# A change to a kernel

A Trainium2 kernel in Tile. Each change is traced through the code before it is run; then its result is given, and at the end why.

## The inputs

From the reference program:

~~~python
D_MODEL = 1024
BATCH = 1
SEQ = 512
DEPTH = 2
CHUNK = 64
PLE_DIM = 256
D_POOL = D_MODEL // 2
D_CONV = D_MODEL - D_POOL
POOL_WINDOWS = (2, 4, 8, 16)
POOL_GROUP = D_POOL // len(POOL_WINDOWS)
CONV_KERNEL = 31
HEAD_DIM = 64
N_HEADS = D_MODEL // HEAD_DIM
LEFT_CHUNKS = 8
BAND = (LEFT_CHUNKS + 1) * CHUNK
MAX_REL_DIST = 256
D_FF = ((8 * D_MODEL // 3) + 127) // 128 * 128
FFN_CONV_KERNEL = 3
N_EVEN = (DEPTH + 1) // 2
N_ODD = DEPTH // 2
DEEPNORM_ALPHA = (2 * DEPTH) ** 0.25
DEEPNORM_BETA = (8 * DEPTH) ** -0.25
LN_EPS = 1e-5
NEG_INF = -1e30
kernel_name = "hybrid_pool_conv_chunkattn_encoder"
_drawn_inputs = setup_inputs
def setup_inputs(seed: int = 0) -> dict:
    key = jax.random.key(seed)
    ks = jax.random.split(key, 32)
    f32 = jnp.float32
    def nrm(k, shape, scale):
        return jax.random.normal(k, shape, f32) * scale
    d_in_even = D_POOL + 2 * D_CONV
    return {
        "x": nrm(ks[0], (BATCH, SEQ, D_MODEL), 1.0),
        "p": nrm(ks[1], (DEPTH, BATCH, SEQ, PLE_DIM), 1.0),
        "mix_w_in": nrm(ks[2], (N_EVEN, D_MODEL, d_in_even), D_MODEL ** -0.5),
        "pool_w": nrm(ks[3], (N_EVEN, len(POOL_WINDOWS), POOL_GROUP, POOL_GROUP), POOL_GROUP ** -0.5),
        "pool_scale": 1.0 + nrm(ks[4], (N_EVEN, D_POOL), 0.1),
        "conv_dw_w": nrm(ks[5], (N_EVEN, CONV_KERNEL, D_CONV), CONV_KERNEL ** -0.5),
        "conv_dw_b": nrm(ks[6], (N_EVEN, D_CONV), 0.02),
        "conv_ln_g": 1.0 + nrm(ks[7], (N_EVEN, D_CONV), 0.02),
        "conv_ln_b": nrm(ks[8], (N_EVEN, D_CONV), 0.02),
        "mix_w_out": nrm(ks[9], (N_EVEN, D_MODEL, D_MODEL), D_MODEL ** -0.5 * DEEPNORM_BETA),
        "attn_w_qkv": nrm(ks[10], (N_ODD, D_MODEL, 3 * D_MODEL), D_MODEL ** -0.5),
        "attn_rel_bias": nrm(ks[11], (N_ODD, N_HEADS, 2 * MAX_REL_DIST + 1), 0.5),
        "attn_w_o": nrm(ks[12], (N_ODD, D_MODEL, D_MODEL), D_MODEL ** -0.5 * DEEPNORM_BETA),
        "ln_mix_g": 1.0 + nrm(ks[13], (DEPTH, D_MODEL), 0.02),
        "ln_mix_b": nrm(ks[14], (DEPTH, D_MODEL), 0.02),
        "ffn_w_up": nrm(ks[15], (DEPTH, D_MODEL, 2 * D_FF), D_MODEL ** -0.5),
        "ffn_dw_w": nrm(ks[16], (DEPTH, FFN_CONV_KERNEL, D_FF), FFN_CONV_KERNEL ** -0.5),
        "ffn_dw_b": nrm(ks[17], (DEPTH, D_FF), 0.02),
        "ffn_w_down": nrm(ks[18], (DEPTH, D_FF, D_MODEL), D_FF ** -0.5 * DEEPNORM_BETA),
        "ple_w_proj": nrm(ks[19], (DEPTH, PLE_DIM, D_MODEL), PLE_DIM ** -0.5),
        "ple_w_gate": nrm(ks[20], (DEPTH, D_MODEL, D_MODEL), D_MODEL ** -0.5),
        "ple_b_gate": nrm(ks[21], (DEPTH, D_MODEL), 0.02),
        "ln_ffn_g": 1.0 + nrm(ks[22], (DEPTH, D_MODEL), 0.02),
        "ln_ffn_b": nrm(ks[23], (DEPTH, D_MODEL), 0.02),
    }
def setup_inputs(seed=0):
    import zlib
    import numpy as np
    out = dict(_drawn_inputs(seed))
    spreads = {}
    factors = {'pool_scale': 2.896,
     'conv_dw_b': 8.0,
     'conv_ln_g': 8.0,
     'conv_ln_b': 8.0,
     'attn_rel_bias': 2.87,
     'ffn_dw_b': 8.0,
     'ple_b_gate': 8.0}
    for name, (base, spread) in spreads.items():
        noise = np.random.default_rng([zlib.crc32(name.encode()), seed]).standard_normal(out[name].shape)
        drawn = base * np.exp(spread * noise) if base else spread * noise
        out[name] = __import__('jax').numpy.asarray(drawn.astype(out[name].dtype))
    for name, factor in factors.items():
        out[name] = (out[name] * factor).astype(out[name].dtype)
    return out
~~~

## The kernel

This version passes the check below. Parts that the changes do not touch are left out, as marked.

~~~python
from collections import deque
from itertools import chain
import concourse.bass as bass
import concourse.tile as tile
from concourse import mybir
from concourse.masks import make_identity
from concourse._compat import with_exitstack
F32 = mybir.dt.float32
F32R = mybir.dt.float32r
AF = mybir.ActivationFunctionType
ALU = mybir.AluOpType
PSUM = bass.MemoryType.PSUM
P = 128
S = 512
D = 1024
KD = D // P
NT = S // P
DFF = 2816
KF = DFF // P
HD = 64
NH = 16
NP = NH // 2
TAPS = 31
PAD = TAPS - 1
POOL_WINDOWS = (2, 4, 8, 16)
CHUNKS = (6, 8, 8)
NB = 7
NRAW = 3
TICK = (6, 4)
LAG = 2
WARM = 2
NOSYNC = mybir.DependencyInfo(mybir.DependencyClass.NoSync, mybir.DependencyReason.DATA)
ALPHA = 4.0 ** 0.25
EPS = 1e-5
NEG = -1e30
C_DW = 0
C_DWB = C_DW + 4 * TAPS
C_CG = C_DWB + 4
C_CB = C_CG + 4
C_PS = C_CB + 4
C_FW = C_PS + 4
C_FB = C_FW + 2 * KF * 3
C_RC = C_FB + 2 * KF
C_N = C_RC + 16 * len(POOL_WINDOWS)
@with_exitstack
def trunk(ctx, tc, x, xt, pt, cols, w_in, w_pool, w_mo, w_qk, w_v, w_o, relb, rows, w_up, w_dn, w_pp, w_pg, out):
    nc = tc.nc
    vec, act, pool, pe = nc.vector, nc.scalar, nc.gpsimd, nc.tensor
    const = ctx.enter_context(tc.tile_pool(name="const", bufs=1))
    bcp = ctx.enter_context(tc.tile_pool(name="bcp", bufs=1))
    big = ctx.enter_context(tc.tile_pool(name="big", bufs=1))
    wp = ctx.enter_context(tc.tile_pool(name="wp", bufs=NB))
    sm = ctx.enter_context(tc.tile_pool(name="sm", bufs=2))
    psp = ctx.enter_context(tc.tile_pool(name="psp", bufs=4, space=PSUM))
    def psa():
        return psp.tile([P, 512], F32, tag="a", name="psa")
    def psb():
        return psp.tile([P, 512], F32, tag="b", name="psb")
    def split_into(hi, lo, src, eng=vec):
        act.copy(hi, src)
        eng.tensor_tensor(lo, src, hi.bitcast(F32), op=ALU.subtract)
    def mm3(o, ah, al, bh, bl, first, last):
        pe.matmul(o, lhsT=ah, rhs=bh, start=first, stop=False)
        pe.matmul(o, lhsT=ah, rhs=bl, start=False, stop=False)
        pe.matmul(o, lhsT=al, rhs=bh, start=False, stop=last)
    mark = [0]
    def pin(engines):
        ins = nc.cur_bb.bb.instructions
        for eng in engines:
            prev = None
            for i in ins[mark[0] :]:
                if i.engine == eng.engine:
                    if prev is not None:
                        tc.add_manual_dep(i, prev.name, NOSYNC, reason="written order")
                    prev = i
        mark[0] = len(ins)
    order = [w_in[u] for u in range(8)] + [w_pp[0], w_pp[1], w_pool] + [w_mo[u] for u in range(8)]
    order += [w_pg[u] for u in range(8)]
    def ffn_order(i):
        f0 = 0
        for nk in CHUNKS:
            order.extend(w_up[i][u] for u in range(2 * f0, 2 * (f0 + nk)))
            for h in range(2):
                u0 = h * (KF // 2) + f0 // 2
                order.extend(w_dn[i][u] for u in range(u0, u0 + nk // 2))
            f0 += nk
    ffn_order(0)
    order += [w_v[u] for u in range(8)] + [w_qk[u] for u in range(2 * NP)] + [w_o[u] for u in range(8)]
    for h in range(2):
        order += [w_pg[8 + 4 * h + u] for u in range(4)] + [w_pp[2 + h]]
    ffn_order(1)
    class Weights:
        def __init__(self):
            self.raw, self.parts = [], []
            self.taken = self.freed = 0
            self.lag, self.auto, self.eng = 0, True, vec
        def piece(self, n, cuts):
            ap = order[n]
            if n == len(self.raw):
                self.raw.append((wp.tile([P, 1024], F32, tag="wraw", name="wraw", bufs=NRAW), ap.shape[-1]))
            c = slice((0, *cuts)[-2], min(cuts[-1], ap.shape[-1]))
            nc.sync.dma_start(self.raw[n][0][:, c], ap[:, c])
        def load(self, n):
            while len(self.raw) < min(n, len(order)):
                self.piece(len(self.raw), (1024,))
        def split(self, cuts=None):
            raw, n = self.raw[len(self.parts)]
            hi = wp.tile([P, 1024], F32R, tag="whi", name="whi")
            lo = wp.tile([P, 1024], F32R, tag="wlo", name="wlo")
            self.parts.append((hi, lo))
            c0 = 0
            for c1 in cuts or (n,):
                split_into(hi[:, c0:c1], lo[:, c0:c1], raw[:, c0:c1], self.eng)
                c0 = c1
                if cuts:
                    yield
        def pump(self, most=NB):
            n = min(len(order), self.freed + NB - self.lag, len(self.parts) + most)
            while len(self.parts) < n:
                self.load(len(self.parts) + NRAW)
                for _ in self.split():
                    pass
            self.load(len(self.parts) + NRAW)
        def take(self):
            self.taken += 1
            while len(self.parts) < self.taken:
                self.pump_one()
            return self.parts[self.taken - 1]
        def pump_one(self):
            assert len(self.parts) < self.freed + NB
            self.load(len(self.parts) + NRAW)
            for _ in self.split():
                pass
        def free(self):
            self.freed += 1
            if self.auto:
                self.pump()
    W = Weights()
    def fm_gen(o, a):
        hi, lo = W.take()
        for k in range(KD):
            c = slice(k * P, k * P + P)
            mm3(o, hi[:, c], lo[:, c], a[0][:, k, :], a[1][:, k, :], k == 0, k == KD - 1)
            if k == KD // 2 - 1:
                yield
        W.free()
    def fm_tile(a):
        o = psa()
        for _ in fm_gen(o, a):
            pass
        return o
    def tm_mm(o, t, unit, kk, a, k0, first, last):
        ts = slice(t * P, (t + 1) * P)
        c = slice(kk * 512, (kk + 1) * 512)
        ah, al = a(k0 + kk)
        mm3(o, ah[:, ts], al[:, ts], unit[0][:, c], unit[1][:, c], first, last)
    def of(pair):
        return lambda k: (pair[0][:, k, :], pair[1][:, k, :])
    def tm_units(o, a, ks, nk):
        unit = None
        for k in ks:
            if k % 2 == 0:
                unit = W.take()
            for t in range(NT):
                tm_mm(o[t], t, unit, k % 2, a, k - k % 2, k == 0, k == nk - 1)
            if k % 2:
                W.free()
            yield
    def tm_first(o, a, nk):
        unit = W.take()
        for t in range(NT):
            for k in range(2):
                tm_mm(o[t], t, unit, k, a, 0, k == 0, k == nk - 1)
            if t == NT - 1:
                W.free()
            if t % 2:
                yield
    def run(gen):
        for _ in gen:
            pass
    class ByToken:
        def __init__(self, a, nk, alloc):
            self.a, self.nk, self.alloc = a, nk, alloc
            self.units, self.o, self.done = None, {}, [0] * NT
        def rest(self, t):
            self.mm(t, range(self.done[t], self.nk))
        def mm(self, t, ks=None):
            if self.units is None:
                self.units = [W.take() for _ in range(self.nk // 2)]
            if t not in self.o:
                self.o[t] = self.alloc()
            for k in range(self.nk) if ks is None else ks:
                self.done[t] = k + 1
                tm_mm(self.o[t], t, self.units[k // 2], k % 2, self.a, k - k % 2, k == 0, k == self.nk - 1)
                if t == NT - 1 and k % 2:
                    W.free()
    def pipeline(acc, pre, tr, mm, ev):
        W.eng = pool
        acc(0)
        acc(1)
        pre(0)
        acc(2)
        pre(1)
        tr(0)
        W.auto = False
        acc(3)
        W.pump(2)
        pre(2)
        W.auto = True
        W.pump()
        tr(1)
        mm(0)
# ... lines 213 to 220 left out
        W.eng = vec
        mm(3)
        ev(3)
    ident = const.tile([P, P], F32, name="ident")
    cst = const.tile([P, C_N], F32, name="cst")
    eps_t = const.tile([P, 1], F32, name="eps_t")
    nhalf = const.tile([P, 1], F32, name="nhalf")
    def col(i):
        return cst[:, i : i + 1]
    r = [const.tile([P, D], F32, name=f"r{t}") for t in range(NT)]
    A0 = (big.tile([P, 8, 512], F32R, name="a0h"), big.tile([P, 8, 512], F32R, name="a0l"))
    wa = big.tile([P, 4, D], F32, tag="a1h", name="wa")
    A1 = [None, big.tile([P, 8, 512], F32R, name="a1l")]
    def bcast_row(i, tag):
        t = bcp.tile([P, D], F32, tag=tag, name=tag)
        nc.sync.dma_start(t, rows[i : i + 1, :].broadcast_to([P, D]))
        return t
    H = (slice(0, 512), slice(512, 1024))
    class Norm:
        def __init__(self, row):
            self.g, self.b = bcast_row(row, "g"), bcast_row(row + 1, "b")
            self.st = [sm.tile([P, 2, 6], F32, tag="st", name="st", bufs=4) for _ in range(NT)]
        def stats(self, t, h):
            vec.bn_stats(self.st[t][:, h, :], r[t][:, H[h]])
        def moments(self, t):
            mv = sm.tile([P, 2], F32, tag="mv", name="mv")
            vec.bn_aggr(mv, self.st[t])
            ve = sm.tile([P, 1], F32, tag="ve", name="ve")
            vec.tensor_scalar(ve, mv[:, 1:2], EPS, None, op0=ALU.add)
            rs = sm.tile([P, 1], F32, tag="rs", name="rs")
            pool.tensor_tensor(rs, ve, nhalf, op=ALU.pow)
            return mv, rs
        def apply(self, t, mv, rs, h):
            c = H[h]
            vec.scalar_tensor_tensor(r[t][:, c], r[t][:, c], mv[:, 0:1], self.g[:, c], op0=ALU.subtract, op1=ALU.mult)
            vec.scalar_tensor_tensor(r[t][:, c], r[t][:, c], rs[:, 0:1], self.b[:, c], op0=ALU.mult, op1=ALU.add)
        def whole(self, t):
            mv, rs = self.moments(t)
            for h in range(2):
                self.apply(t, mv, rs, h)
    def transposed(t, dst):
        for h in range(2):
            p = psa()
            for f in range(4):
                pe.transpose(p[:, f * P : (f + 1) * P], r[t][:, h * 512 + f * P : h * 512 + (f + 1) * P], ident)
            dh = dst[0][:, 4 * h : 4 * h + 4, t * P : (t + 1) * P]
            dl = dst[1][:, 4 * h : 4 * h + 4, t * P : (t + 1) * P]
            split_into(dh, dl, p.rearrange("p (f c) -> p f c", f=4))
    def residual(t, h, o, scale):
        c = H[h]
        if scale:
            vec.scalar_tensor_tensor(r[t][:, c], r[t][:, c], ALPHA, o, op0=ALU.mult, op1=ALU.add)
        else:
            vec.tensor_tensor(r[t][:, c], r[t][:, c], o, op=ALU.add)
    class Gate:
        def __init__(self, h, bg, mp, tag, pp=None, pth=None):
            self.tag = tag
            self.h, self.bg, self.mp, self.pp, self.pth = h, bg, mp, pp, pth
            self.by = ByToken(of(A0), KD, psa)
            self.q, self.u = {}, None
        def mm(self, t):
            self.by.mm(t)
            if self.pp is None:
                if self.u is None:
                    self.u = W.take()
                self.q[t] = psb()
                for k in range(2):
                    tm_mm(self.q[t], t, self.u, k, of(self.pth), 0, k == 0, k == 1)
                if t == NT - 1:
                    W.free()
        def ev(self, t):
            c = H[self.h]
            s = self.mp.tile([P, 512], F32, tag=self.tag, name="gs", bufs=2)
            vec.tensor_tensor(s, self.by.o[t], self.bg[:, c], op=ALU.add)
            act.activation(s, s, AF.Sigmoid)
            q = self.q[t] if self.pp is None else self.pp[t][:, c]
            vec.tensor_tensor(s, s, q, op=ALU.mult)
            residual(t, self.h, s, True)
    def mix_to_gate(norm, by, gates):
        def pre(t):
            residual(t, 1, by.o[t], True)
            norm.stats(t, 1)
            norm.whole(t)
        pipeline(by.rest, pre, lambda t: transposed(t, A0), gates[0].mm, gates[0].ev)
        for t in range(NT):
            gates[1].mm(t)
            if t:
                gates[1].ev(t - 1)
        gates[1].ev(NT - 1)
    def feed_forward(i, nxt):
        with tc.tile_pool(name=f"ffn{i}", bufs=2, reuse_waits="tile") as fp:
            own = (fp.tile([P, 8, 512], F32R, name="hh", bufs=1), fp.tile([P, 8, 512], F32R, name="hl", bufs=1))
            norm = None
            f0 = 0
            for ci, nk in enumerate(CHUNKS):
                hh, hl = own if ci == 1 else A1
                for f in range(nk):
                    ft = f0 + f
                    pg = fm_tile(A0)
                    t = fp.tile([P, S], F32, tag="t", name="t", bufs=2)
# ... lines 321 to 326 left out
                    hr = fp.tile([P, S], F32, tag="hr", name="hr", bufs=2)
# ... lines 328 to 347 left out
                def pre(t):
                    residual(t, 1, by.o[t], False)
                    norm.stats(t, 1)
                    norm.whole(t)
                def final(t):
                    residual(t, 1, by.o[t], False)
                    norm.stats(t, 1)
                    mv, rs = norm.moments(t)
                    for h in range(2):
                        norm.apply(t, mv, rs, h)
                        nc.sync.dma_start(out[t * P : (t + 1) * P, H[h]], r[t][:, H[h]])
                if nxt:
                    pipeline(by.mm, pre, lambda t: transposed(t, A0), nxt.mm, nxt.ev)
                else:
                    for t in range(NT):
                        by.mm(t)
# ... lines 364 to 366 left out
    with tc.tile_pool(name="mix", bufs=1, reuse_waits="tile") as mp:
        xr = [mp.tile([P, D], F32, tag="pp", name="xr", bufs=4) for _ in range(4)]
        cuts = (256, 1024)
        W.piece(0, cuts[:1])
        nc.sync.dma_start(xr[0][:, H[0]], xt[0][:, H[0]])
        W.piece(1, cuts[:1])
        nc.sync.dma_start(xr[0][:, H[1]], xt[0][:, H[1]])
        W.piece(0, cuts)
        W.piece(1, cuts)
        for u in range(1, 4):
            nc.sync.dma_start(xr[u], xt[u])
        nc.sync.dma_start(cst, cols)
        W.load(3)
        vec.memset(eps_t, EPS)
        vec.memset(nhalf, -0.5)
        warm = mp.tile([P, S], F32, tag="sg", name="warm", bufs=2)
        vec.memset(warm, 0.0)
        act.activation(warm[:, :1], warm[:, :1], AF.Sigmoid)
        wps = psb()
        for n in range(WARM):
            pe.matmul(wps, lhsT=warm[:, :P], rhs=warm, start=True, stop=True)
        ones = mp.tile([P, P], F32, name="ones")
        pool.memset(ones, 1.0 / 512.0)
        glus = [mp.tile([P, PAD + S], F32, tag="glu", name="glu", bufs=4) for _ in range(4)]
        for g in glus:
            pool.memset(g[:, :PAD], 0.0)
        make_identity(nc, ident)
        bg, convs, hs = deque(), deque(), []
        def tap(on_pool):
            k, np_, nd, c, glu, h, acc = convs[0]
            w = col(C_DW + c * TAPS + k)
            src = glu[:, k : k + S]
            if on_pool:
                if np_ == 0:
                    act.activation(h, src, AF.Copy, scale=w)
                else:
                    pr = mp.tile([P, S], F32, tag="pr", name="pr", bufs=4)
                    act.activation(pr, src, AF.Copy, scale=w)
                    pool.tensor_tensor(h, h, pr, op=ALU.add)
                np_ += 1
            else:
                if nd == 0:
                    vec.tensor_scalar(acc, src, w, col(C_DWB + c), op0=ALU.mult, op1=ALU.add)
                else:
                    vec.scalar_tensor_tensor(acc, src, w, acc, op0=ALU.mult, op1=ALU.add)
                nd += 1
            convs[0] = (k + 1, np_, nd, c, glu, h, acc)
            if k + 1 == TAPS:
                convs.popleft()
                bg.append(lambda: vec.tensor_tensor(h, h, acc, op=ALU.add))
        def tick(n, m):
            for i in range(max(n, m)):
                if i < m and convs:
                    tap(True)
                if i < n:
                    if bg and (i % 2 == 0 or not convs):
                        bg.popleft()()
                    elif convs:
                        tap(False)
        def conv(c, pv, pg):
            sg = mp.tile([P, S], F32, tag="sg", name="sg", bufs=2)
            act.activation(sg, pg, AF.Sigmoid)
            glu = glus[c]
            vec.tensor_tensor(glu[:, PAD:], pv, sg, op=ALU.mult)
            h = mp.tile([P, S], F32, tag="h", name="h", bufs=4)
            hs.append(h)
            convs.append((0, 0, 0, c, glu, h, psb()))
        NW = len(POOL_WINDOWS)
        bands = mp.tile([P, NW, 256], F32R, name="bands")
        corr = [mp.tile([P, NW, 16], F32R, name=f"corr{e}") for e in range(2)]
        def make_bands():
            for g, win in enumerate(POOL_WINDOWS):
                m = mp.tile([P, 256], F32, tag="pm", name="pm", bufs=2)
                pool.memset(m, 1.0 / win)
                pool.affine_select(m, m, pattern=[[1, 256]], compare_op=ALU.is_ge, fill=0.0, base=0, channel_multiplier=-1)
                pool.affine_select(
                    m, m, pattern=[[-1, 256]], compare_op=ALU.is_ge, fill=0.0, base=win - 1, channel_multiplier=1
                )
                cm = mp.tile([P, 16], F32, tag="pc", name="pc", bufs=2)
                rc = cst[:, C_RC + 16 * g : C_RC + 16 * g + 16]
                vec.scalar_tensor_tensor(cm, rc, 1.0 / win, m[:, :16], op0=ALU.subtract, op1=ALU.mult)
                vec.tensor_scalar(cm, cm, float(win), None, op0=ALU.mult)
                split_into(corr[0][:, g, :], corr[1][:, g, :], cm)
                pool.affine_select(
                    m, m, pattern=[[1, 256]], compare_op=ALU.not_equal, fill=1.0 / win - 1.0, base=0, channel_multiplier=-1
                )
                act.copy(bands[:, g, :], m)
        am = (A1[1][:, 0:4, :], A1[1][:, 4:8, :])
        def group(t):
            ts = slice(t * P, (t + 1) * P)
            o = psa()
            ov = o.rearrange("p (u c) -> p u c", u=4)
            for k in range(KD):
                lhs = xr[k // 2][:, H[k % 2]][:, ts]
                pe.matmul(ov, lhsT=lhs, rhs=wa[:, :, k * P : (k + 1) * P], start=k == 0, stop=k == KD - 1)
            split_into(am[0][:, t, :], am[1][:, t, :], o)
        def window(g):
            o = psa()
            gs = slice(g * P, (g + 1) * P)
            for e in range(2):
                for t in (0, 2, 1, 3):
                    n = min(256, S - t * P)
                    lhs = am[e][:, t, gs]
                    pe.matmul(
                        o[:, t * P : t * P + n], lhsT=lhs, rhs=bands[:, g, :n], start=e == 0 and t == 0, stop=False
                    )
            for n, (e, c) in enumerate(((0, 0), (0, 1), (1, 0))):
                pe.matmul(o[:, :16], lhsT=am[e][:, 0, gs], rhs=corr[c][:, g, :], start=False, stop=n == 2)
            split_into(A1[0][:, g, :], A1[0][:, 4 + g, :], o)
        s0, s1 = W.split(cuts), W.split(cuts)
        o = [psa(), psa()]
        def x_split(k):
            c = H[k % 2]
            split_into(A0[0][:, k, :], A0[1][:, k, :], xr[k // 2][:, c])
        next(s0)
        x_split(0)
        next(s1)
        x_split(1)
        us = [W.take(), W.take()]
        for k in range(KD):
            c = slice(k * P, k * P + P)
            for i in range(2):
                mm3(o[i], us[i][0][:, c], us[i][1][:, c], A0[0][:, k, :], A0[1][:, k, :], k == 0, k == KD - 1)
            if k == 0:
                next(s0)
                next(s1)
            if k + 2 < KD:
                x_split(k + 2)
        W.lag, W.auto = LAG, False
        W.free()
        W.free()
        conv(0, *o)
        tick(4, 3)
        W.pump()
        for c in range(1, 4):
            pv = fm_tile(A0)
            tick(*TICK)
            W.pump()
            pg = fm_tile(A0)
            tick(*TICK)
            W.pump()
            conv(c, pv, pg)
            nc.sync.dma_start(wa[:, c, :], w_in[8 + c])
            if c == 1:
                nc.sync.dma_start(wa[:, 0, :], w_in[8])
        make_bands()
        for t in range(NT):
            nc.sync.dma_start(r[t], x[t * P : (t + 1) * P, :])
        for t in range(NT):
            group(t)
            tick(*TICK)
            W.pump()
        norm = Norm(0)
        pth = [mp.tile([P, 2, S], F32R, name=f"pth{e}") for e in range(2)]
        for k in range(2):
            raw = mp.tile([P, S], F32, tag="pr", name="ptr", bufs=4)
            nc.sync.dma_start(raw, pt[0][:, H[k]])
            split_into(pth[0][:, k, :], pth[1][:, k, :], raw)
        pp = [mp.tile([P, D], F32, tag="pp", name="pp", bufs=4) for _ in range(NT)]
        for h in range(2):
            u = W.take()
            for t in range(NT):
                o = psa()
                for k in range(2):
                    tm_mm(o, t, u, k, of(pth), 0, k == 0, k == 1)
                act.copy(pp[t][:, H[h]], o)
            W.free()
            tick(*TICK)
            W.pump()
            if h == 0:
                A1[0] = big.tile([P, 8, 512], F32R, tag="a1h", name="a1h")
                for g in range(NW):
                    window(g)
        W.auto = True
        while bg or convs:
            tick(2, 1)
        y = A1[:]
        wpl = W.take()
        for g in range(4):
            o = psa()
            gs = slice(g * P, (g + 1) * P)
            mm3(o, wpl[0][:, gs], wpl[1][:, gs], A1[0][:, g, :], A1[0][:, 4 + g, :], True, True)
            yh = y[0][:, g, :]
            act.activation(yh, o, AF.Copy, scale=col(C_PS + g))
            vec.scalar_tensor_tensor(y[1][:, g, :], o, col(C_PS + g), yh.bitcast(F32), op0=ALU.mult, op1=ALU.subtract)
        W.free()
        o = [psb() for _ in range(NT)]
        first = tm_units(o, of(y), range(KD), KD)
        pm = psa()
        for c in range(4):
            pe.matmul(pm, lhsT=ones, rhs=hs[c], start=c == 0, stop=c == 3)
        sqs = []
        for c in range(4):
            vec.tensor_tensor(hs[c], hs[c], pm, op=ALU.subtract)
            sq = mp.tile([P, S], F32, tag="pr", name="sq", bufs=4)
            act.activation(sq, hs[c], AF.Square)
            sqs.append(sq)
        next(first)
        next(first)
        pvr = psa()
        for t in range(NT):
            for c in range(4):
                pe.matmul(pvr[:, t : t + 1], lhsT=sqs[c][:, t * P : (t + 1) * P], rhs=ones[:, 0:1], start=c == 0, stop=c == 3)
        ve = sm.tile([P, NT], F32, tag="nm", name="ve4")
        vec.tensor_scalar(ve, pvr[:, :NT], EPS, None, op0=ALU.add)
        rs = sm.tile([P, NT], F32, tag="rc", name="rs4")
        pool.tensor_tensor(rs, ve, nhalf.broadcast_to([P, NT]), op=ALU.pow)
        next(first)
        dg = mp.tile([P, S], F32, tag="sg", name="dg", bufs=2)
        for t in range(NT):
            vec.tensor_scalar(dg[:, t * P : (t + 1) * P], ident, rs[:, t : t + 1], 512.0, op0=ALU.mult, op1=ALU.mult)
        rstd = psa()
        pe.matmul(rstd, lhsT=ones, rhs=dg, start=True, stop=True)
        next(first)
        for c in range(4):
            vec.tensor_tensor(hs[c], hs[c], rstd, op=ALU.mult)
            yb = mp.tile([P, S], F32, tag="pr", name="yb", bufs=4)
            act.activation(yb, hs[c], AF.Silu, bias=col(C_CB + c), scale=col(C_CG + c))
            split_into(y[0][:, 4 + c, :], y[1][:, 4 + c, :], yb)
        W.lag = 0
        run(first)
        for t in range(NT):
            residual(t, 0, o[t], True)
            norm.stats(t, 0)
        bgate = bcast_row(2, "bg")
        mix_to_gate(norm, ByToken(of(y), KD, psa), [Gate(h, bgate, mp, "sg", pp=pp) for h in range(2)])
    vv = [a.rearrange("p k c -> p (k c)").rearrange("p (t q e d) -> p t q e d", t=NT, q=4, e=4) for a in A1]
    def v_split(h, t, o):
        src = o.rearrange("p (q e d) -> p q e d", q=4, e=2)
        split_into(vv[h][:, t, :, 0:4:3, :], vv[h][:, t, :, 1:3, :], src)
    class V:
        by = ByToken(of(A0), KD, psa)
        mm = by.mm
        def ev(t):
            v_split(0, t, V.by.o[t])
    feed_forward(0, V)
    pin(())
    with tc.tile_pool(name="attn", bufs=1, reuse_waits="tile") as mp:
        o = [psb() for _ in range(NT)]
        run(tm_units(o, of(A0), range(KD), KD))
        for t in range(NT):
            v_split(1, t, o[t])
        qh, ql = ([mp.tile([P, S], F32R, name=f"q{n}{e}") for e in range(2)] for n in "hl")
        own = (slice(0, 64), slice(64, P))
        oth = own[::-1]
        for e in range(2):
            vec.memset(ql[e][oth[e], :].bitcast(F32), 0.0)
        ph, pl = (mp.tile([P, 1408], F32R, name=f"p{n}") for n in "hl")
        for a in (ph, pl):
            vec.memset(a[:, 896:1024].bitcast(F32), 0.0)
        at0 = mp.tile([P, 2, 4, S], F32R, name="at0")
        at1 = A1[0].rearrange("p (a k) c -> p a k c", a=2)
        def at(k):
            a = at0 if k < 4 else at1
            return a[:, 0, k % 4, :], a[:, 1, k % 4, :]
        kks = {}
        def project():
            for p in range(NP):
# ... lines 625 to 627 left out
                kk = kks[p] = [mp.tile([P, S], F32R, tag=f"kk{e}", name="kk", bufs=2) for e in range(2)]
# ... lines 629 to 646 left out
        SO = (0, 128, 384, 768)
        def load_bias(i):
            bt = bts[i] = mp.tile([P, S], F32, tag="bt", name="bt", bufs=2)
            nc.sync.dma_start(bt, relb[i])
            pool.memset(bt[:64, S - 64 :], NEG)
        def scores(i):
            p, e = divmod(i, 2)
            kk, bt = kks[p][e], bts[i]
            mx = sm.tile([P, NT], F32, tag="mx", name="mx")
            s = mp.tile([P, 1280], F32, tag="s", name="s", bufs=2)
# ... lines 657 to 666 left out
            nm = sm.tile([P, NT], F32, tag="nm", name="nm")
            vec.tensor_scalar(nm, mx, -1.0, None, op0=ALU.mult)
            ss[i] = (s, nm)
        def exps(i):
            s, nm = ss[i]
            sums = sm.tile([P, NT], F32, tag="sums", name="sums")
            for b in (3, 2, 1, 0):
                c = slice(SO[b], SO[b] + P * (b + 1))
                act.activation(s[:, c], s[:, c], AF.Exp, bias=nm[:, b : b + 1], accum_out=sums[:, b : b + 1])
            rc = sm.tile([P, NT], F32, tag="rc", name="rc")
            vec.reciprocal(rc, sums)
            for b in (3, 2, 1, 0):
                n = P * (b + 1)
                c = slice(SO[b], SO[b] + n)
                pool.tensor_tensor(s[:, c], s[:, c], rc[:, b : b + 1].broadcast_to([P, n]), op=ALU.mult)
        PO = (0, 512, 1152, 1024)
        def probs(i):
            s, _ = ss.pop(i)
            for js in ((0,), (1,), (3, 2)):
                bank = psb()
                n = 0
                for j in js:
                    for b in range(j, NT):
                        pe.transpose(bank[:, n : n + P], s[:, SO[b] + j * P : SO[b] + (j + 1) * P], ident)
                        n += P
                so = PO[js[0]]
                split_into(ph[:, so : so + n], pl[:, so : so + n], bank[:, :n])
        oos = {}
        def values(i):
            p, e = divmod(i, 2)
            if e == 0:
                oos[p] = mp.tile([P, S], F32, tag="oo", name="oo", bufs=1)
# ... lines 699 to 712 left out
        for _ in range(9):
# ... lines 714 to 717 left out
        def fill():
            nonlocal wo, wo0
            if wo is None:
                if next(proj, 0) != 0:
                    return
                wo0 = [psa() for _ in range(NT)]
                wo = chain(tm_first(wo0, at, KD), tm_units(wo0, at, range(2, KD), KD))
            next(wo)
# ... lines 726 to 751 left out
        pth = [ph[:, :D].rearrange("p (k t) -> p k t", k=2), pl[:, :D].rearrange("p (k t) -> p k t", k=2)]
        raw = mp.tile([P, D], F32, tag="s", name="ptr", bufs=2)
# ... lines 754 to 757 left out
    feed_forward(1, None)
def _fm(w, np):
    g = w.shape[1] // P
    return w.reshape(KD, P, g, P).transpose(2, 1, 0, 3).reshape(g, P, D)
def _tm(w, np):
    k, h = w.shape[0] // 256, w.shape[1] // 512
    w = w.reshape(k, 2, P, h, 512).transpose(3, 0, 2, 1, 4)
    return w.reshape(h * k, P, 1024)
def _pairs(a, b, np):
    k = a.shape[0]
    return np.stack([a.reshape(k, -1, P), b.reshape(k, -1, P)], axis=2).reshape(k, -1)
def kernel(**inputs):
# ... lines 770 to 775 left out
    w_in = v["mix_w_in"][0]
# ... lines 777 to 780 left out
    def cols(a):
        n, c = a.shape
        return a.reshape(n, c // P, P).transpose(2, 1, 0).reshape(P, -1)
# ... lines 784 to 814 left out
    args = [nc.dram_tensor(k, a.shape, mybir.dt.from_np(a.dtype), kind="ExternalInput").ap() for k, a in arrays.items()]
    args.append(nc.dram_tensor("out_0", (S, D), F32, kind="ExternalOutput").ap())
# ... lines 817 to 821 left out
~~~

## The check

Each version is built for the chip and then run in the instruction-level simulator with its race detector on. The run must end, and the outputs must be finite and agree with the reference within bounds. A version can fail by a data race, a semaphore race, a deadlock, NaN or inf, wrong values, a read of memory that it has not written, or a refusal by the build. The simulator fills memory that was never written with NaN and refuses most reads of bytes that still belong to an earlier tile. Tile gives a tile its slot at its first write; tiles of one tag take their slots in the order in which the code first writes them, while other ready work may be reordered; a deadlock over slots is found when the kernel is built.

## Change 1, to the kernel above

~~~diff
--- before.py
+++ after.py
@@ -1,5 +1,5 @@
 from collections import deque
-from itertools import chain
+from itertools import chain, cycle
 import concourse.bass as bass
 import concourse.tile as tile
 from concourse import mybir
@@ -29,6 +29,8 @@
 TICK = (6, 4)
 LAG = 2
 WARM = 2
+POOLED = range(8, 12)
+PE_TAPS = 2
 NOSYNC = mybir.DependencyInfo(mybir.DependencyClass.NoSync, mybir.DependencyReason.DATA)
 ALPHA = 4.0 ** 0.25
 EPS = 1e-5
@@ -51,11 +53,14 @@
     big = ctx.enter_context(tc.tile_pool(name="big", bufs=1))
     wp = ctx.enter_context(tc.tile_pool(name="wp", bufs=NB))
     sm = ctx.enter_context(tc.tile_pool(name="sm", bufs=2))
-    psp = ctx.enter_context(tc.tile_pool(name="psp", bufs=4, space=PSUM))
+    psp = ctx.enter_context(tc.tile_pool(name="psp", bufs=2, space=PSUM))
+    def bank(tag):
+        return psp.tile([P, 512], F32, tag=tag, name=f"ps{tag}", bufs=4 if tag == "b" else 2)
+    turns = cycle("aacc")
     def psa():
-        return psp.tile([P, 512], F32, tag="a", name="psa")
+        return bank(next(turns))
     def psb():
-        return psp.tile([P, 512], F32, tag="b", name="psb")
+        return bank("b")
     def split_into(hi, lo, src, eng=vec):
         act.copy(hi, src)
         eng.tensor_tensor(lo, src, hi.bitcast(F32), op=ALU.subtract)
@@ -74,7 +79,7 @@
                         tc.add_manual_dep(i, prev.name, NOSYNC, reason="written order")
                     prev = i
         mark[0] = len(ins)
-    order = [w_in[u] for u in range(8)] + [w_pp[0], w_pp[1], w_pool] + [w_mo[u] for u in range(8)]
+    order = [w_in[u] for u in range(12)] + [w_pool, w_mo[0], w_mo[1], w_pp[0], w_pp[1]] + [w_mo[u] for u in range(2, 8)]
     order += [w_pg[u] for u in range(8)]
     def ffn_order(i):
         f0 = 0
@@ -104,9 +109,13 @@
             while len(self.raw) < min(n, len(order)):
                 self.piece(len(self.raw), (1024,))
         def split(self, cuts=None):
-            raw, n = self.raw[len(self.parts)]
-            hi = wp.tile([P, 1024], F32R, tag="whi", name="whi")
-            lo = wp.tile([P, 1024], F32R, tag="wlo", name="wlo")
+            u = len(self.parts)
+            raw, n = self.raw[u]
+            if u in POOLED:
+                hi, lo = (w[:, u - POOLED[0], :] for w in wa)
+            else:
+                hi = wp.tile([P, 1024], F32R, tag="whi", name="whi")
+                lo = wp.tile([P, 1024], F32R, tag="wlo", name="wlo")
             self.parts.append((hi, lo))
             c0 = 0
             for c1 in cuts or (n,):
@@ -144,8 +153,8 @@
             if k == KD // 2 - 1:
                 yield
         W.free()
-    def fm_tile(a):
-        o = psa()
+    def fm_tile(a, alloc=psa):
+        o = alloc()
         for _ in fm_gen(o, a):
             pass
         return o
@@ -229,8 +238,8 @@
         return cst[:, i : i + 1]
     r = [const.tile([P, D], F32, name=f"r{t}") for t in range(NT)]
     A0 = (big.tile([P, 8, 512], F32R, name="a0h"), big.tile([P, 8, 512], F32R, name="a0l"))
-    wa = big.tile([P, 4, D], F32, tag="a1h", name="wa")
-    A1 = [None, big.tile([P, 8, 512], F32R, name="a1l")]
+    wa = [big.tile([P, 4, D], F32R, tag=f"a1{e}", name=f"wa{e}") for e in "hl"]
+    A1 = [None, None]
     def bcast_row(i, tag):
         t = bcp.tile([P, D], F32, tag=tag, name=tag)
         nc.sync.dma_start(t, rows[i : i + 1, :].broadcast_to([P, D]))
@@ -386,34 +395,63 @@
         for n in range(WARM):
             pe.matmul(wps, lhsT=warm[:, :P], rhs=warm, start=True, stop=True)
         ones = mp.tile([P, P], F32, name="ones")
-        pool.memset(ones, 1.0 / 512.0)
+        pool.memset(ones, 1.0)
+        nmean = mp.tile([P, P], F32, name="nmean")
+        pool.memset(nmean, -1.0 / P)
+        mcol = mp.tile([P, 1], F32, name="mcol")
+        pool.memset(mcol, 1.0 / 512.0)
         glus = [mp.tile([P, PAD + S], F32, tag="glu", name="glu", bufs=4) for _ in range(4)]
         for g in glus:
             pool.memset(g[:, :PAD], 0.0)
         make_identity(nc, ident)
         bg, convs, hs = deque(), deque(), []
+        early = cycle("abbabb")
+        def pse():
+            return bank(next(early))
+        def seed(n):
+            c, glu = n["c"], n["glu"]
+            n["acc"] = bank("c")
+            for k in range(PE_TAPS):
+                d = mp.tile([P, P], F32, tag="dt", name="dt", bufs=2)
+                act.activation(d, ident, AF.Copy, scale=col(C_DW + c * TAPS + k))
+                last = k == PE_TAPS - 1 and c < 2
+                pe.matmul(n["acc"], lhsT=d, rhs=glu[:, k : k + S], start=k == 0, stop=last)
+            if c >= 2:
+                pe.matmul(n["acc"], lhsT=nmean, rhs=h0, start=False, stop=True)
         def tap(on_pool):
-            k, np_, nd, c, glu, h, acc = convs[0]
+            n = convs[0]
+            k, c, h = n["k"], n["c"], n["h"]
             w = col(C_DW + c * TAPS + k)
-            src = glu[:, k : k + S]
+            src = n["glu"][:, k : k + S]
+            if n["acc"] is None:
+                seed(n)
             if on_pool:
-                if np_ == 0:
+                if n["np"] == 0:
                     act.activation(h, src, AF.Copy, scale=w)
                 else:
                     pr = mp.tile([P, S], F32, tag="pr", name="pr", bufs=4)
                     act.activation(pr, src, AF.Copy, scale=w)
                     pool.tensor_tensor(h, h, pr, op=ALU.add)
-                np_ += 1
+                n["np"] += 1
             else:
-                if nd == 0:
-                    vec.tensor_scalar(acc, src, w, col(C_DWB + c), op0=ALU.mult, op1=ALU.add)
-                else:
-                    vec.scalar_tensor_tensor(acc, src, w, acc, op0=ALU.mult, op1=ALU.add)
-                nd += 1
-            convs[0] = (k + 1, np_, nd, c, glu, h, acc)
-            if k + 1 == TAPS:
+                vec.scalar_tensor_tensor(n["acc"], src, w, n["acc"], op0=ALU.mult, op1=ALU.add)
+            n["k"] += 1
+            if n["k"] == TAPS:
                 convs.popleft()
-                bg.append(lambda: vec.tensor_tensor(h, h, acc, op=ALU.add))
+                bg.append(lambda: close(n))
+        h0 = None
+        def close(n):
+            nonlocal h0
+            c, h = n["c"], n["h"]
+            vec.scalar_tensor_tensor(h, h, col(C_DWB + c), n["acc"], op0=ALU.add, op1=ALU.add)
+            if c == 0:
+                h0 = mp.tile([P, S], F32, tag="h0", name="h0", bufs=1)
+                act.copy(h0, h)
+            if c < 2:
+                sh = pse()
+                pe.matmul(sh, lhsT=nmean, rhs=h0, start=True, stop=True)
+                vec.tensor_tensor(h, h, sh, op=ALU.add)
+            hs.append(h)
         def tick(n, m):
             for i in range(max(n, m)):
                 if i < m and convs:
@@ -429,8 +467,7 @@
             glu = glus[c]
             vec.tensor_tensor(glu[:, PAD:], pv, sg, op=ALU.mult)
             h = mp.tile([P, S], F32, tag="h", name="h", bufs=4)
-            hs.append(h)
-            convs.append((0, 0, 0, c, glu, h, psb()))
+            convs.append({"k": PE_TAPS, "np": 0, "c": c, "glu": glu, "h": h, "acc": None})
         NW = len(POOL_WINDOWS)
         bands = mp.tile([P, NW, 256], F32R, name="bands")
         corr = [mp.tile([P, NW, 16], F32R, name=f"corr{e}") for e in range(2)]
@@ -451,30 +488,40 @@
                     m, m, pattern=[[1, 256]], compare_op=ALU.not_equal, fill=1.0 / win - 1.0, base=0, channel_multiplier=-1
                 )
                 act.copy(bands[:, g, :], m)
-        am = (A1[1][:, 0:4, :], A1[1][:, 4:8, :])
+        make_bands()
+        am = []
         def group(t):
             ts = slice(t * P, (t + 1) * P)
-            o = psa()
+            o = pse()
             ov = o.rearrange("p (u c) -> p u c", u=4)
             for k in range(KD):
-                lhs = xr[k // 2][:, H[k % 2]][:, ts]
-                pe.matmul(ov, lhsT=lhs, rhs=wa[:, :, k * P : (k + 1) * P], start=k == 0, stop=k == KD - 1)
-            split_into(am[0][:, t, :], am[1][:, t, :], o)
-        def window(g):
-            o = psa()
-            gs = slice(g * P, (g + 1) * P)
-            for e in range(2):
-                for t in (0, 2, 1, 3):
-                    n = min(256, S - t * P)
-                    lhs = am[e][:, t, gs]
-                    pe.matmul(
-                        o[:, t * P : t * P + n], lhsT=lhs, rhs=bands[:, g, :n], start=e == 0 and t == 0, stop=False
-                    )
-            for n, (e, c) in enumerate(((0, 0), (0, 1), (1, 0))):
-                pe.matmul(o[:, :16], lhsT=am[e][:, 0, gs], rhs=corr[c][:, g, :], start=False, stop=n == 2)
-            split_into(A1[0][:, g, :], A1[0][:, 4 + g, :], o)
+                ks = slice(k * P, (k + 1) * P)
+                mm3(ov, A0[0][:, k, ts], A0[1][:, k, ts], wa[0][:, :, ks], wa[1][:, :, ks], k == 0, k == KD - 1)
+            a = mp.tile([P, 2, S], F32R, tag="pp", name="am", bufs=4)
+            split_into(a[:, 0, :], a[:, 1, :], o)
+            am.append(a)
+        def windows():
+            o = [pse() for _ in range(NW)]
+            for ts in ((0, 2, 1), (3,)):
+                for g in range(NW):
+                    gs = slice(g * P, (g + 1) * P)
+                    for t in ts:
+                        n = min(256, S - t * P)
+                        for e in range(2):
+                            pe.matmul(
+                                o[g][:, t * P : t * P + n],
+                                lhsT=am[t][:, e, gs],
+                                rhs=bands[:, g, :n],
+                                start=t + e == 0,
+                                stop=t == 3 and e == 1,
+                            )
+                        if t == 0:
+                            for e, c in ((0, 0), (0, 1), (1, 0)):
+                                pe.matmul(o[g][:, :16], lhsT=am[0][:, e, gs], rhs=corr[c][:, g, :], start=False, stop=False)
+                    if ts == (3,):
+                        split_into(A1[0][:, g, :], A1[1][:, g, :], o[g])
         s0, s1 = W.split(cuts), W.split(cuts)
-        o = [psa(), psa()]
+        o = [pse(), pse()]
         def x_split(k):
             c = H[k % 2]
             split_into(A0[0][:, k, :], A0[1][:, k, :], xr[k // 2][:, c])
@@ -499,87 +546,112 @@
         tick(4, 3)
         W.pump()
         for c in range(1, 4):
-            pv = fm_tile(A0)
+            pv = fm_tile(A0, pse)
             tick(*TICK)
             W.pump()
-            pg = fm_tile(A0)
+            pg = fm_tile(A0, pse)
             tick(*TICK)
             W.pump()
             conv(c, pv, pg)
-            nc.sync.dma_start(wa[:, c, :], w_in[8 + c])
-            if c == 1:
-                nc.sync.dma_start(wa[:, 0, :], w_in[8])
-        make_bands()
+        pth = [mp.tile([P, 2, S], F32R, name=f"pth{e}") for e in range(2)]
+        raws = [mp.tile([P, S], F32, tag="pr", name="ptr", bufs=4) for k in range(2)]
+        for k in range(2):
+            nc.sync.dma_start(raws[k], pt[0][:, H[k]])
         for t in range(NT):
             nc.sync.dma_start(r[t], x[t * P : (t + 1) * P, :])
+        for _ in POOLED:
+            W.take()
+            W.free()
         for t in range(NT):
             group(t)
+            if t == 0:
+                for k in range(2):
+                    split_into(pth[0][:, k, :], pth[1][:, k, :], raws[k])
             tick(*TICK)
             W.pump()
         norm = Norm(0)
-        pth = [mp.tile([P, 2, S], F32R, name=f"pth{e}") for e in range(2)]
-        for k in range(2):
-            raw = mp.tile([P, S], F32, tag="pr", name="ptr", bufs=4)
-            nc.sync.dma_start(raw, pt[0][:, H[k]])
-            split_into(pth[0][:, k, :], pth[1][:, k, :], raw)
+        A1[:] = (big.tile([P, 8, 512], F32R, tag=f"a1{e}", name=f"a1{e}") for e in "hl")
+        windows()
+        tick(*TICK)
+        W.pump()
+        y = A1[:]
+        wpl = W.take()
+        for g in range(4):
+            o = pse()
+            gs = slice(g * P, (g + 1) * P)
+            mm3(o, wpl[0][:, gs], wpl[1][:, gs], y[0][:, g, :], y[1][:, g, :], True, True)
+            yh = y[0][:, g, :]
+            act.activation(yh, o, AF.Copy, scale=col(C_PS + g))
+            vec.scalar_tensor_tensor(y[1][:, g, :], o, col(C_PS + g), yh.bitcast(F32), op0=ALU.mult, op1=ALU.subtract)
+        W.free()
+        tick(3, 2)
+        W.pump()
+        o = [psb() for _ in range(NT)]
+        first = tm_units(o, of(y), range(KD), KD)
+        for k in range(4):
+            next(first)
+            tick(3, 2)
+            W.pump()
+        pvr = bank("c")
+        def sums(c):
+            sq = mp.tile([P, S], F32, tag="sq", name="sq", bufs=2)
+            act.activation(sq, hs[c], AF.Square)
+            for n, a in enumerate((sq, hs[c])):
+                for t in range(NT):
+                    i = n * NT + t
+                    pe.matmul(
+                        pvr[:, i : i + 1],
+                        lhsT=a[:, t * P : (t + 1) * P],
+                        rhs=mcol,
+                        start=c == 0 and i == 0,
+                        stop=c == 3 and i == 2 * NT - 1,
+                        skip_group_check=True,
+                    )
         pp = [mp.tile([P, D], F32, tag="pp", name="pp", bufs=4) for _ in range(NT)]
         for h in range(2):
             u = W.take()
             for t in range(NT):
-                o = psa()
+                q = bank("a")
                 for k in range(2):
-                    tm_mm(o, t, u, k, of(pth), 0, k == 0, k == 1)
-                act.copy(pp[t][:, H[h]], o)
+                    tm_mm(q, t, u, k, of(pth), 0, k == 0, k == 1)
+                act.copy(pp[t][:, H[h]], q)
+                if h == 0 and t < 3 and t < len(hs):
+                    sums(t)
+                if h == 0:
+                    tick(2, 1)
             W.free()
-            tick(*TICK)
+            if h == 0:
+                while bg or convs:
+                    tick(2, 1)
+                for c in range(min(3, len(hs)), 4):
+                    pass
             W.pump()
-            if h == 0:
-                A1[0] = big.tile([P, 8, 512], F32R, tag="a1h", name="a1h")
-                for g in range(NW):
-                    window(g)
         W.auto = True
-        while bg or convs:
-            tick(2, 1)
-        y = A1[:]
-        wpl = W.take()
-        for g in range(4):
-            o = psa()
-            gs = slice(g * P, (g + 1) * P)
-            mm3(o, wpl[0][:, gs], wpl[1][:, gs], A1[0][:, g, :], A1[0][:, 4 + g, :], True, True)
-            yh = y[0][:, g, :]
-            act.activation(yh, o, AF.Copy, scale=col(C_PS + g))
-            vec.scalar_tensor_tensor(y[1][:, g, :], o, col(C_PS + g), yh.bitcast(F32), op0=ALU.mult, op1=ALU.subtract)
-        W.free()
-        o = [psb() for _ in range(NT)]
-        first = tm_units(o, of(y), range(KD), KD)
-        pm = psa()
-        for c in range(4):
-            pe.matmul(pm, lhsT=ones, rhs=hs[c], start=c == 0, stop=c == 3)
-        sqs = []
-        for c in range(4):
-            vec.tensor_tensor(hs[c], hs[c], pm, op=ALU.subtract)
-            sq = mp.tile([P, S], F32, tag="pr", name="sq", bufs=4)
-            act.activation(sq, hs[c], AF.Square)
-            sqs.append(sq)
-        next(first)
-        next(first)
-        pvr = psa()
-        for t in range(NT):
-            for c in range(4):
-                pe.matmul(pvr[:, t : t + 1], lhsT=sqs[c][:, t * P : (t + 1) * P], rhs=ones[:, 0:1], start=c == 0, stop=c == 3)
-        ve = sm.tile([P, NT], F32, tag="nm", name="ve4")
-        vec.tensor_scalar(ve, pvr[:, :NT], EPS, None, op0=ALU.add)
+        done = 3
+        for c in range(done, 4):
+            sums(c)
+        mean = sm.tile([P, NT], F32, tag="nm", name="mean")
+        vec.tensor_copy(mean, pvr[:, NT : 2 * NT])
+        sqm = sm.tile([P, NT], F32, tag="sqm", name="sqm")
+        vec.scalar_tensor_tensor(sqm, mean, -1.0, mean, op0=ALU.mult, op1=ALU.mult)
+        ve = sm.tile([P, NT], F32, tag="ve4", name="ve4")
+        vec.scalar_tensor_tensor(ve, pvr[:, :NT], EPS, sqm, op0=ALU.add, op1=ALU.add)
         rs = sm.tile([P, NT], F32, tag="rc", name="rs4")
         pool.tensor_tensor(rs, ve, nhalf.broadcast_to([P, NT]), op=ALU.pow)
-        next(first)
-        dg = mp.tile([P, S], F32, tag="sg", name="dg", bufs=2)
-        for t in range(NT):
-            vec.tensor_scalar(dg[:, t * P : (t + 1) * P], ident, rs[:, t : t + 1], 512.0, op0=ALU.mult, op1=ALU.mult)
-        rstd = psa()
-        pe.matmul(rstd, lhsT=ones, rhs=dg, start=True, stop=True)
-        next(first)
+        both = []
+        for n in range(2):
+            if n:
+                vec.tensor_tensor(mean, mean, rs, op=ALU.mult)
+            dg = mp.tile([P, S], F32, tag="sg", name="dg", bufs=2)
+            v = mean if n else rs
+            for t in range(NT):
+                vec.tensor_scalar(dg[:, t * P : (t + 1) * P], ident, v[:, t : t + 1], None, op0=ALU.mult)
+            b = bank("c")
+            pe.matmul(b, lhsT=ones, rhs=dg, start=True, stop=True)
+            both.append(b)
         for c in range(4):
-            vec.tensor_tensor(hs[c], hs[c], rstd, op=ALU.mult)
+            vec.tensor_tensor(hs[c], hs[c], both[0], op=ALU.mult)
+            vec.tensor_tensor(hs[c], hs[c], both[1], op=ALU.subtract)
             yb = mp.tile([P, S], F32, tag="pr", name="yb", bufs=4)
             act.activation(yb, hs[c], AF.Silu, bias=col(C_CB + c), scale=col(C_CG + c))
             split_into(y[0][:, 4 + c, :], y[1][:, 4 + c, :], yb)
~~~

### Trace

1. The hunks, in order.
 - Imports and constants: `cycle`, `POOLED = range(8, 12)`, `PE_TAPS = 2`.
 - PSUM: tags `a` (2), `c` (2), `b` (4). `psa` cycles "aacc".
 - `order`: `w_in` 0..11, `w_pool`, `w_mo` 0-1, `w_pp` 0-1, `w_mo` 2..7.
 - `split`: units 8..11 go into `wa`, now two F32R tiles on tags `a1h`, `a1l`. `A1` starts as two Nones.
 - `fm_tile` takes an allocator.
 - Mix: `ones` becomes 1.0. New tags are `nmean`, `mcol`, `dt`, `h0`, `sq`, `sqm`, `ve4`. `tap` is rewritten, `seed` and `close` are added.
 - `group` uses `mm3` and `am` on tag `pp`. `windows` holds four banks. `pth` loads earlier.
 - LayerNorm becomes E[h²] − mean², with `sums`.

2. PSUM space. 2 + 2 + 4 = 8 banks of 2 KiB, which is the whole 16 KiB per partition. It fits.

3. Weight accounting. Takes run 0-7 (conv), 8-11 (the `POOLED` loop), 12 (`w_pool`), 13-14 (`first`, four `next`), 15-16 (`w_pp`), 17-18 (`run(first)`), 19-22 (`ByToken`). This matches `order` entry by entry. With `freed` = 12 and `lag` = 2, `pump` reaches 17 parts, so five `whi` slots out of seven are live. The pooled units take none, so freeing them before `group` releases nothing that is still read.

4. Does `sums` skip a chunk, since `t < len(hs)` is decided while the code is traced?
 - Each conv now has 29 taps. `tick(4, 3)` gives conv 0 seven, and the two ticks at c=1 bring it to 27.
 - At c=2, i=0 finishes it; `close(0)` runs at i=2, and conv 1 stands at 7, then 17.
 - At c=3 conv 1 reaches 27, then closes in the second tick, and conv 2 stands at 7.
 - The group ticks take conv 2 to 17 and 27, then close it with conv 3 at 7; the fourth gives 17.
 - The tick after `windows()` gives 27. `tick(3, 2)` after `wpl` finishes conv 3 at i=0 and closes it at i=1.
 - So `len(hs)` is 4 before `pp`; `sums(0..2)` run at t=0..2 and `sums(3)` after. The lookup closes.

5. `h0` before its first read outside `close`: `seed(2)` runs in the second tick of c=3. `close(0)` assigned it during c=2 and `act.copy(h0, h)` wrote it. Chunks 0 and 1 get the shift in `close`, chunks 2 and 3 through `rhs=h0` in the seed, so all four move by the same per-token value, which LayerNorm removes.

6. Written-bits. In `pvr`, only c=0, i=0 has `start`. The Trainium skill's PSUM page says that flag clears the bits over the whole bank in the written quadrants, and a later matmul overwrites where a bit is clear and adds where it is set. Columns 1..7 are therefore overwritten at c=0 and summed after. In `windows`, t=0 starts on columns 0-255, t=2 finds 256-511 clear, and t=1 and t=3 add. Both are sound.

7. Bank waits. The `early` sequence puts the four windows on b, a, b, b (calls 14 to 17), within 2 and 4. `acc` holds at most two `c` banks: conv 3's seed comes after `close(1)`. Then `pvr`, `both[0]` and `both[1]` use `c`; the readers of `pvr` (`mean`, `ve`) are written before `both[1]`. The rest of `pipeline` is partly left out, so its waits are not judged.

8. Operands. `ve` has one PSUM input (`pvr`), and `sqm` is in SBUF. `pool.tensor_tensor(rs, ve, ...)` stays in SBUF. `d` is a diagonal of taps, legal as an F32 stationary operand beside F32 `glu`. `dg` is unscaled, but `ones` is now 1.0, so the product of 512 and 1/512 is preserved.

9. SBUF space, because new tags appear and no mix tag disappears. Per partition, in bytes, sizes rounded up to 32:
 - `const`: ident 512, cst (380 floats) 1536, eps_t and nhalf 64, four r 16384: 18496.
 - `bcp`: g, b, bg: 12288.
 - `big`: A0 pair 32768, tags a1h and a1l 32768: 65536.
 - `wp`: whi 7 × 4096, wlo 7 × 4096, wraw 3 × 4096: 69632.
 - `sm`: st 256 and seven small tags of 64: 704.
 These live throughout: 166656.
 - `mix` before: pp 16384, sg 4096, ones 512, glu 4 × 2176 = 8704, pr 8192, h 8192, bands 4096, corr 512, pm 2048, pc 128, pth 8192: 61056.
 The passing total is 227712. The skill's SBUF page gives 224 KiB active per partition, 229376 bytes. That leaves 1664 bytes.

10. The same page puts usable space near 208 KiB after descriptor scratch, and the passing version is above that figure. So this build evidently does not hold all of that scratch back; the physical 229376 is then the most generous possible limit.

11. Growth: nmean 512, mcol 32, dt 2 × 512 = 1024, h0 2048, sq 2 × 2048 = 4096, making 7712 in `mix`; sqm and ve4 add 128 in `sm`. New total: 227712 + 7840 = 235552, which is 6176 above 229376.

12. Could something have shrunk to pay for it? `wa` took one 16 KiB tag before and now occupies both a1h and a1l, which `A1` already reserved. `am` (2 × 512 × 4 = 4096) shares `pp` unchanged. `pr`, `sg`, `h`, `pm`, `pc` and `pth` keep their sizes, and `NB` and `NRAW` are unchanged. `mix` is open while all five outer pools are. Dropping the rounding saves a few hundred bytes at most. The overflow stands.

13. Weighing. The tap counts, bits, bank order and arithmetic all close; the one failing place is space, where 7840 new bytes meet 1664 free. It is met while the build lays out memory, before any run, and on every schedule. The forecast is a refusal by the build for lack of SBUF.

Verdict before the run: the build refuses it (chance of passing: 8 in 100).

### Result

The version was refused by the build.

~~~text
ValueError: Not enough space for pool "mix" with 67.15625 kb per partition, max_allocated=0 in MemoryType.SB. There was 59.96875 kb per partition left
  Pool allocated at kernel.py:376
  line 890, in kernel: trunk(tc, *args)
~~~

## Trying a fix

Step 11 found this fault: its growth of 7712 makes `mix` 68768 bytes, the message's 67.15625 kb. The 59.96875 kb left is 61408 bytes, so 7360 must go. Idle slots can supply it: `pr` for `sq`, `bg` for `h0`, and `b` for the band mask `m`.

~~~diff
--- before.py
+++ after.py
@@ -446,5 +446,5 @@
             vec.scalar_tensor_tensor(h, h, col(C_DWB + c), n["acc"], op0=ALU.add, op1=ALU.add)
             if c == 0:
-                h0 = mp.tile([P, S], F32, tag="h0", name="h0", bufs=1)
+                h0 = bcp.tile([P, S], F32, tag="bg", name="h0", bufs=1)
                 act.copy(h0, h)
             if c < 2:
@@ -474,5 +474,5 @@
         def make_bands():
             for g, win in enumerate(POOL_WINDOWS):
-                m = mp.tile([P, 256], F32, tag="pm", name="pm", bufs=2)
+                m = bcp.tile([P, 256], F32, tag="b", name="pm", bufs=1)
                 pool.memset(m, 1.0 / win)
                 pool.affine_select(m, m, pattern=[[1, 256]], compare_op=ALU.is_ge, fill=0.0, base=0, channel_multiplier=-1)
@@ -595,5 +595,5 @@
         pvr = bank("c")
         def sums(c):
-            sq = mp.tile([P, S], F32, tag="sq", name="sq", bufs=2)
+            sq = mp.tile([P, S], F32, tag="pr", name="sq", bufs=4)
             act.activation(sq, hs[c], AF.Square)
             for n, a in enumerate((sq, hs[c])):
~~~

`mix` loses 4096 for `sq`, 2048 for `h0` and 2048 for `pm`, so it needs 60576 bytes of 61408. The `bcp` slots are already 4096 bytes each. All masks are used before `Norm(0)`, `h0` is last read by `seed(3)` before `bgate`, and `sq` comes after the taps. The new slot waits therefore close. The remaining risk is a fault in the change's PSUM order or sums that the refusal hid, which keeps the chance below certainty. Chance of passing: 77 in 100.

The patched version passed the check.

The run confirms that the patched version fits and passes the whole check; it was not run on a chip. No hunk was tested alone. The patch cures the overflow. It gives up overlap: the masks have one buffer instead of two, the `b` and `bg` row loads wait for the masks and `h0`, and `sq` shares four `pr` slots with the tap products and `yb`. Tag `sg`, whose slots are also 2048 bytes, is another candidate for `sq`.

## Why change 1 failed

A pool must fit in the SBUF that the pools still open leave free. That rule comes from the message. Before the change, "sm" held 128 bytes less, so `mix` had 61536 bytes for its 61056: only 480 spare bytes protected these lines.

On a chip. The build refuses this version, so no program exists and nothing reaches a chip.

The trace in hindsight. The forecast was right, for the real cause. Steps 9 and 11 decided it: the sum of the mix tags and the growth give exactly the size that the message reports.

False steps:
- Step 9: "That leaves 1664 bytes" (repeated in step 13). The message implies 480.
- Step 11: "6176 above 229376". The shortfall is 7360. Both are off by 1184 bytes, which the printed lines do not explain.

Step 7's "calls 14 to 17" holds when the calls are counted from zero. Two first banks, six conv tiles, two closes and four groups come first, so the letters b, a, b, b are right.

The result settles step 10's doubt: no 16 KiB is held back from the printed totals. The patched version's pass bears out that no second fault stood behind the refusal. Step 7 left `pipeline` unjudged, and that version passed with it unchanged.

To carry over. When a change adds a tag, or raises the largest tile or the `bufs` of one, while the open pools nearly fill SBUF, sum every tag as padded size times `bufs` over all the pools that are open together, and compare the growth with the spare bytes.
